# A change to a kernel

A Trainium2 kernel in raw Bass. Each change is traced through the code before it is run; then its result is given, and at the end why.

## The inputs

From the reference program:

~~~python
D_MODEL = 1024
BATCH = 1
SEQ = 256
DEPTH = 2
N_MIXERS = 4
N_PER_MIXER = tuple((DEPTH - m + N_MIXERS - 1) // N_MIXERS for m in range(N_MIXERS))
PLE_DIM = 256
ROPE_THETA = 10000.0
EPS = 1e-6
Q_BLOCK = 128
D_FF = (-((-8 * D_MODEL) // 3) + 255) // 256 * 256
GLA_HEADS = 4
GLA_DK = D_MODEL // 2
GLA_DV = D_MODEL
GLA_HK = GLA_DK // GLA_HEADS
GLA_HV = GLA_DV // GLA_HEADS
GLA_RANK = 16
GLA_TAU = 16.0
GLA_CHUNK = 64
GLA_IN = 2 * GLA_DK + 2 * GLA_DV + 2 * GLA_RANK
DIFF_HEAD_DIM = 64
DIFF_HEADS = D_MODEL // (2 * DIFF_HEAD_DIM)
DIFF_IN = 3 * D_MODEL
SSD_D_INNER = 2 * D_MODEL
SSD_HEAD_DIM = 64
SSD_HEADS = SSD_D_INNER // SSD_HEAD_DIM
SSD_GROUPS = 8
SSD_STATE = 128
SSD_CONV = 5
SSD_CHUNK = 128
SSD_CONV_DIM = SSD_D_INNER + 2 * SSD_GROUPS * SSD_STATE
SSD_IN = SSD_D_INNER + SSD_CONV_DIM + 2 * SSD_HEADS
DIL_PAIRS = ((128, 1), (512, 4), (2048, 16))
DIL_GROUPS = len(DIL_PAIRS)
DIL_HEADS = 16
DIL_HEAD_DIM = 64
DIL_WIDTH = DIL_HEADS * DIL_HEAD_DIM
def setup_inputs(seed=0):
    out = dict(first_inputs(seed))
    for name, value in second_inputs(seed + 1).items():
        if name != "x":
            out[name + "_2"] = value
    return out
def setup_inputs(seed=0):
    import zlib
    import numpy as np
    out = dict(_drawn_inputs(seed))
    spreads = {}
    factors = {'ple_norm': 4.369,
     'gla_b_gate_f': 8.0,
     'gla_b_gate_b': 8.0,
     'diff_lam_q1': 4.683,
     'diff_lam_k1': 6.922,
     'diff_lam_q2': 3.745,
     'diff_lam_k2': 6.36,
     'norm_g_2': 4.069,
     'q_norm_g_2': 8.0,
     'k_norm_g_2': 8.0}
    for name, (base, spread) in spreads.items():
        noise = np.random.default_rng([zlib.crc32(name.encode()), seed]).standard_normal(out[name].shape)
        drawn = base * np.exp(spread * noise) if base else spread * noise
        out[name] = jnp.asarray(drawn.astype(out[name].dtype))
    for name, factor in factors.items():
        out[name] = (out[name] * factor).astype(out[name].dtype)
    return out
~~~

## The kernel

This version passes the check below. Parts that the changes do not touch are left out, as marked.

~~~python
import math
from contextlib import ExitStack
import numpy as np
import concourse.bass as bass
from concourse import mybir
from concourse.alu_op_type import AluOpType as ALU
F32 = mybir.dt.float32
F32R = mybir.dt.float32r
U32 = mybir.dt.uint32
ACT = mybir.ActivationFunctionType
AXX = mybir.AxisListType.X
P = 128
SEQ, D = 256, 1024
TT = SEQ // P
KT = D // P
NW = 512
# ... lines 17 to 19 left out
FT = FF // 256
# ... lines 21 to 25 left out
GLA_H, GLA_HK, GLA_HV, GLA_C, GLA_R = 4, 128, 256, 64, 16
# ... lines 27 to 159 left out
K_ID, K_TRI, K_MASK, K_COS, K_SIN, K_DIST, N_CONST = 0, 128, 384, 640, 768, 896, 896 + 384
R_GQ, R_GK, R_LAM, N_ROWS = 0, 128, 256, 512
T_BANKS = (4, 5, 6, 7)
# ... lines 163 to 168 left out
class Count:
    def __init__(self, sem):
        self.sem, self.value = sem, {}
    def up(self, name, by=1):
        self.value[name] = self.value.get(name, 0) + by
        return self.value[name]
    def wait(self, eng, name, value):
        if value > 0:
            eng.wait_ge(self.sem(name), value)
def build(nc, stream, x, p, cols_d, rows_d, consts_d, wgate_d, out):
    ctx = ExitStack()
    with ctx:
# ... lines 181 to 183 left out
        def sem(name):
            if name not in sems:
                sems[name] = ctx.enter_context(nc.semaphore(name))
            return sems[name]
        bank = [ctx.enter_context(nc.psum_tensor(f"bank{b}", [P, NW], F32)) for b in range(8)]
# ... lines 189 to 194 left out
        X = (sb("x_hi", [P, KT, SEQ], F32R), sb("x_lo", [P, KT, SEQ], F32R))
# ... lines 196 to 208 left out
        ident = consts[:, K_ID:K_ID + P]
# ... lines 210 to 231 left out
        edges = kD[:, 1, 0:NW + GLA_C]
# ... lines 233 to 290 left out
        mpT = sb("mb_pT", [P, 4, 3 * P], scope=s)
        mgain = sb("mb_gain", [P, 2], scope=s)
        mss = sb("mb_ss", [P, 3, TT * 8], scope=s)
        mstat = sb("mb_stat", [P, 2, 4], scope=s)
        msum = sb("mb_sum", [P, TT, MB_H], scope=s)
        mrec = sb("mb_rec", [P, TT, MB_H], scope=s)
        s.close()
        O_BANK = (4, 7, 4, 7)
        X_BANK = (4, 5)
        S_BANK = ((4, 5), (6, 7))
        GLA_EDGE = (0, 3)
        DF_Y_BANK = (7, 7, 4, 5)
        DF_T_BANK, DF_SPLIT = (7, 6), 6
        def p_parts(n, k):
            return p_tok[:, n, :, :].rearrange("p t n -> p (t n)")\
                .rearrange("p (i t j b) -> p j t i b", i=P // B, t=TT, j=2)[:, k]
        def h_parts(kt, t):
            return hland[:, :, :].rearrange("p i (k t b) -> p i k t b", k=4, t=TT)[:, :, kt, t, :]
# ... lines 309 to 328 left out
        s_dram = nc.dram_tensor("residual_blocks", (len(PIECES), P, NW), F32, kind="Internal").ap()
        ffn_dram = nc.dram_tensor("ffn_blocks", (2 * FT, P, NW), F32, kind="Internal").ap()
        block = ctx.enter_context(nc.Block())
        def layer(n):
            return (FFN_IN0, FFN_OUT0, PLE0) if n == 0 else (FFN_IN1, FFN_OUT1, PLE1)
# ... lines 334 to 342 stand in the diff
            for g in range(4):
                at = slice(g // 2 * GLA_K, (g // 2 + 1) * GLA_K)
                sp.dma_start(wg[32 * g:32 * g + GLA_R, :], wgate_d[g // 2 * GLA_R:(g // 2 + 1) * GLA_R, at])\
                    .then_inc(sem("wg_in"), 16)
                sp.dma_start(wg[32 * g + GLA_R:32 * g + GLA_R + 1, :], wgate_d[32:33, at]).then_inc(sem("wg_in"), 16)
# ... lines 348 to 366 left out
            def middle(n, tin):
                for t in range(FT):
# ... lines 369 to 372 left out
                    c.up(f"ffn_out{par}", 16)
# ... lines 374 to 466 left out
        def _(pool):
            c = Count(sem)
            def step(ins):
                ins.then_inc(sem("pool_step"), 1)
                c.wait(pool, "pool_step", c.up("pool_step"))
# ... lines 472 to 498 left out
            step(nc.gpsimd.memset(ident, 0.0))
            nc.gpsimd.affine_select(ident, ident, pattern=[[-1, P]], compare_op=ALU.not_equal, fill=1.0, base=0,
                                    channel_multiplier=1).then_inc(sem("ident"), 1)
            nc.gpsimd.memset(neg_half[:, :], -0.5).then_inc(sem("pool_step"), 1)
            c.wait(pool, "pool_step", c.up("pool_step"))
            row_norm(0)
            for hd in range(GLA_H):
                pool.wait_ge(sem("gla_sq"), TT * (hd + 1))
                both = slice(hd, TT * GLA_H, GLA_H)
# ... lines 508 to 521 left out
            for _, what, arg in df_order("pool"):
                if what == "sums":
                    for k in range(TT):
                        at = slice(k * 8, (k + 1) * 8)
# ... lines 526 to 567 left out
        def _(act):
# ... lines 569 to 578 left out
            def lhs_hi(dst, gain, banks, kt0=None):
                kt0 = 2 * (banks[0] - T_BANKS[0]) if kt0 is None else kt0
                for n, b in enumerate(banks):
                    c.wait(act, "lhs_filled", c.up("lhs_filled"))
                    kt = kt0 + 2 * n
                    for k in range(2):
                        scale = 1.0 if gain is None else gain(kt + k)
                        last = A(dst[0][:, kt + k, :], bank[b][:, k * SEQ:(k + 1) * SEQ], ACT.Copy, scale=scale)
                    last.then_inc(sem("lhs_hi"), 1)
            def norm_gain(j):
                return lambda kt: cols[:, C_NORM + j * KT + kt:C_NORM + j * KT + kt + 1]
            def pair_hi(gain, dst, name, kt0):
                q = slot(name)
                act.wait_ge(sem(f"g_land{q}"), 16 * turn(name))
                for k in range(2):
                    A(dst[0][:, kt0 + k, :].rearrange("p (t i b) -> p t i b", t=TT, b=B),
                      landed(name).rearrange("p i (k t b) -> p k t i b", k=2, t=TT)[:, k], ACT.Copy,
                      scale=gain(kt0 + k)).then_inc(sem("g_hi"), 1)
            def mixer_lhs(j, dst, out):
                split_to(END[out + 4] - 1 + AHEAD + 1)
                lhs_hi(dst, norm_gain(j), (4,))
                squares(j, 0)
                pair_hi(norm_gain(j), dst, f"mix{(j - 1) // 3} h1", 2)
# ... lines 602 to 604 left out
            def second_hi(j, dst, name, base):
                split_to(base + 8)
                for q in range(2):
                    pair_hi(norm_gain(j), dst, f"{name} q{q}", 4 + 2 * q)
# ... lines 609 to 613 left out
            def square(j, half, t):
# ... lines 615 to 617 left out
                c.up("stats")
            def next_lhs(j, dst, tile):
                first = tile + 1
                split_to(END[first] + 2 + AHEAD)
                lhs_hi(dst, norm_gain(j), (4,))
                squares(j, 0)
                split_to(END[first + 1] + 1 + AHEAD)
                pair_hi(norm_gain(j), dst, "mb h1", 2)
                squares(j, 1)
                second_hi(j, dst, "mb", END[first + 1])
            def evacuate(tile, j, dst, width, signal, func=ACT.Copy, scale=None):
                act.wait_ge(sem("rstd"), j + 1)
                c.wait(act, "w_used", done_at(tile))
                for t in range(TT):
                    A(dst(t), bank[2 * (tile % 2) + t][:, 0:width], func,
                      scale=(scale if scale is not None else rstd[:, j, :])[:, t:t + 1]).then_inc(sem(signal), 1)
# ... lines 634 to 643 left out
            A(whi[:, 1, 0:NW], raw[:, 1, 0:NW], ACT.Copy).then_inc(sem("w_hi_first"), 1)
            act.wait_ge(sem("raw1"), 16)
            A(whi[:, 1, NW:], raw[:, 1, NW:], ACT.Copy).then_inc(sem("w_hi"), 1)
            act.wait_ge(sem("raw0"), 16)
            A(wz[:, :, 0, :], raw[:, 0, 0:Z_COLS].rearrange("p (k n) -> p k n", k=KT), ACT.Copy)\
# ... lines 649 to 655 stand in the diff
                split_to(n + 2)
# ... lines 657 to 662 stand in the diff
                if t == 3:
                    act.wait_ge(sem("gla_in"), 4)
                if t % 2 == 1:
                    evacuate(GLA_IN + t, 0, lambda k: gv[:, k, half], NW, "gla_in")
                else:
                    evacuate(GLA_IN + t, 0, lambda k: gr[:, k, half], NW, "gla_in", func=ACT.Silu)
            for u, step, arg in gla_order("act"):
# ... lines 670 to 692 left out
                elif step == "out":
                    act.wait_ge(sem("gla_head"), arg + 1)
                    for t in range(TT):
# ... lines 696 to 698 left out
                        c.up("gla_sq")
                elif step == "yhi":
                    pair_hi(gla_gain, Y, f"gla{arg // 2} q{arg % 2}", 2 * arg)
            def ffn(n, src):
# ... lines 703 to 705 left out
                def tile(t):
                    split_to(done_at(t) + AHEAD)
                    c.wait(act, "w_used", done_at(t))
                    for k in range(TT):
                        A(sg[:, (t - tin) % 2, k, :], bank[2 * (t % 2) + k][:, 0:256], ACT.Silu,
                          scale=rstd[:, j, k:k + 1]).then_inc(sem("ffn_silu"), 1)
                        c.up("ffn_silu")
# ... lines 713 to 727 left out
                for kt in range(4):
                    A(src[0][:, kt, :].rearrange("p (t i b) -> p t i b", t=TT, b=B),
                      hland[:, :, :].rearrange("p i (k t b) -> p k t i b", k=4, t=TT)[:, kt], ACT.Copy,
                      scale=norm_gain(j)(kt)).then_inc(sem("h_hi"), 1)
# ... lines 732 to 734 left out
                pair_hi(norm_gain(j), src, f"ple{n} q0", 4)
                pair_hi(norm_gain(j), src, f"ple{n} q1", 6)
                A(spare[:, n:n + 1], cols[:, 0:1], ACT.Sigmoid)
                act.wait_ge(sem("rstd"), j + 1)
                for half in range(2):
# ... lines 740 to 748 left out
                    if half == 0:
                        split_to(END[t + 2] + 2 + AHEAD)
                        squares(j + 1, 0)
                        for k in range(TT):
                            act.wait_ge(sem(f"g_land{k}"), 16 * turn(f"gate{n} t{k}"))
                            for kt in range(4):
                                last = A((Y if src is X else X)[0][:, kt, k * P:(k + 1) * P].rearrange("p (i b) -> p i b", b=B),
                                         sland[:, k, :, kt * B:(kt + 1) * B], ACT.Copy, scale=norm_gain(j + 1)(kt))
# ... lines 757 to 759 left out
                if n == 0:
                    lhs_hi(Y, norm_gain(j + 1), (6,))
                squares(j + 1, 1)
                if n == 0:
                    split_to(END[DF_IN] + 2 + AHEAD)
                    pair_hi(norm_gain(j + 1), Y, "df q1", 6)
                if n == 1:
                    second_hi(j + 1, X, "cv", END[CV_IN] - 1)
            ffn(0, X)
# ... lines 769 to 786 left out
            def df_exp(hd):
                if DF_P_AFTER[hd] is not None:
# ... lines 789 to 819 left out
            for u, step, arg in df_order("act"):
# ... lines 821 to 834 left out
                elif step == "pair":
                    lhs_hi(X, lambda kt: cols[:, C_DF:C_DF + 1], (DF_Y_BANK[arg],), 2 * arg)
            ffn(1, Y)
            def conv_tile(t):
                split_to(done_at(t) + (3 if t == CV_IN else AHEAD))
                c.wait(act, "w_used", done_at(t))
                for k in range(TT):
# ... lines 842 to 845 left out
                    c.up("cv_act")
# ... lines 847 to 849 left out
            next_lhs(7, X, CV_OUT)
            def mb_tile(t):
                m = MB_QK.index(t) if t in MB_QK else None
                if m is not None:
# ... lines 854 to 916 left out
        def _(dve):
# ... lines 918 to 920 left out
            def split_to(end):
                for u in range(pos[0], min(end, UNITS)):
                    c.wait(dve, "w_hi", u + 1)
                    V.tensor_tensor(wlo[:, u % SLOTS, :], raw[:, u % SLOTS, :],
                                    whi[:, u % RING, :].bitcast(F32), ALU.subtract).then_inc(sem("w_lo"), 1)
                pos[0] = max(pos[0], min(end, UNITS))
            def lhs_lo(dst, gain, banks, kt0=None):
                kt0 = 2 * (banks[0] - T_BANKS[0]) if kt0 is None else kt0
                for n, b in enumerate(banks):
                    c.wait(dve, "lhs_hi", c.up("lhs_hi"))
                    kt = kt0 + 2 * n
                    if gain is None:
                        V.tensor_tensor(dst[1][:, kt:kt + 2, :], bank[b][:, :].rearrange("p (k s) -> p k s", k=2),
                                        dst[0][:, kt:kt + 2, :].bitcast(F32), ALU.subtract)\
                            .then_inc(sem("lhs"), 1)
                        continue
                    for k in range(2):
                        last = V.scalar_tensor_tensor(dst[1][:, kt + k, :], bank[b][:, k * SEQ:(k + 1) * SEQ],
                                                      gain(kt + k), dst[0][:, kt + k, :].bitcast(F32),
                                                      ALU.mult, ALU.subtract)
                    last.then_inc(sem("lhs"), 1)
            def norm_gain(j):
                return lambda kt: cols[:, C_NORM + j * KT + kt:C_NORM + j * KT + kt + 1]
            def residual(tile, half, end=None):
                end = END[tile + 1] if end is None else end
# ... lines 946 to 950 left out
            def pair_blk(name, news, kt0, first, src=h):
                if turn(name) > 1:
                    dve.wait_ge(sem(f"g_out{slot(name)}"), 16 * (turn(name) - 1))
                for t in range(TT):
                    if first:
                        dve.wait_ge(sem("h_new"), news + t + 1)
                    at = slice(kt0 * P, (kt0 + 2) * P)
# ... lines 958 to 960 left out
            def pair_lo(gain, dst, name, kt0):
                n = piece(name)
                for k in range(2):
                    kt = kt0 + k
                    dve.wait_ge(sem("g_hi"), 2 * n + k + 1)
                    for t in range(TT):
                        at = slice(t * P, (t + 1) * P)
                        part = landed(name).rearrange("p i (k t b) -> p k t i b", k=2, t=TT)[:, k, t]
                        last = V.scalar_tensor_tensor(dst[1][:, kt, at].rearrange("p (i b) -> p i b", b=B), part,
                                                      gain(kt),
                                                      dst[0][:, kt, at].bitcast(F32).rearrange("p (i b) -> p i b", b=B),
                                                      ALU.mult, ALU.subtract)
# ... lines 973 to 976 left out
            def second_lo(j, dst, name, base):
                split_to(base + 8)
                for q in range(2):
                    pair_lo(norm_gain(j), dst, f"{name} q{q}", 4 + 2 * q)
                dve.wait_ge(sem("g_lhs"), piece(f"{name} q1") + 1)
            def parts_out(out, j, dst):
# ... lines 983 to 985 left out
                lhs_lo(dst, norm_gain(j), (4,))
                residual(out + 3, 1)
                name, news = f"mix{(j - 1) // 3}", 4 * (j - 1) + 2
                pair_blk(name + " q0", news, 4, True)
                pair_lo(norm_gain(j), dst, name + " h1", 2)
# ... lines 991 to 1004 stand in the diff
                                  ident[part:part + 32, part + d * GLA_R:part + (d + 1) * GLA_R].unsqueeze(1)
                                  .to_broadcast([32, TT, GLA_R])).then_inc(sem("gla_spread"), 1)
# ... lines 1007 to 1014 stand in the diff
                lhs_lo(X, norm_gain(0), (T_BANKS[n],))
                if n == 0:
                    dve.wait_ge(sem("w_hi"), 1)
                    V.tensor_tensor(wlo[:, 1, :], raw[:, 1, :], whi[:, 1, :].bitcast(F32), ALU.subtract)\
                        .then_inc(sem("w_lo"), 1)
                    pos[0] = 2
                    dve.wait_ge(sem("w_hi"), 2)
                    V.tensor_tensor(wz[:, :, 1, :], raw[:, 0, 0:Z_COLS].rearrange("p (k n) -> p k n", k=KT),
                                    wz[:, :, 0, :].bitcast(F32), ALU.subtract).then_inc(sem("w_lo"), 1)
# ... lines 1024 to 1026 left out
            def gla_grown(d):
# ... lines 1028 to 1031 left out
                edge = GLA_C - 1 if d == 0 else 0
                V.tensor_copy(decay[:, d, :], grown[d][0].rearrange("p (a i) -> p a i", i=GLA_C)[:, :, edge])\
# ... lines 1034 to 1036 left out
                for ch, at in (((0, 1), (0, 1)), ((1, 3), (2, 4))) if d == 0 else (((3, 4), (3, 4)), ((1, 3), (0, 2))):
                    V.tensor_tensor(s4[:, :, at[0]:at[1], :], k4[:, :, ch[0]:ch[1], :],
                                    decays(d)[:, :, ch[0]:ch[1]].unsqueeze(3).to_broadcast([P, GLA_H, ch[1] - ch[0], GLA_C]),
                                    ALU.mult).then_inc(sem("gla_kD"), 1)
                dve.wait_ge(sem("gla_kD"), 3 * d + 1)
                V.tensor_tensor(s4[:, :, 1 + d, :], s4[:, :, 3 * d, :],
                                decays(d)[:, :, 1 + d].unsqueeze(2).to_broadcast([P, GLA_H, GLA_C]), ALU.mult)\
                    .then_inc(sem("gla_kD"), 1)
            def gla_far(d):
# ... lines 1046 to 1050 left out
                V.tensor_tensor(f4[:, :, 1 - at, :], q4[:, :, far, :],
                                decays(d)[:, :, near].unsqueeze(2).to_broadcast([P, GLA_H, GLA_C]), ALU.mult)\
                    .then_inc(sem("gla_qEE"), 1)
            def gla_probs(t):
                if t == 0:
                    dve.wait_ge(sem("gla_gated"), 6)
                    dve.wait_ge(sem("consts_in"), 16)
                    V.memset(consts[GLA_C:P, K_MASK + P:K_MASK + P + GLA_C], 1.0).then_inc(sem("gla_mask"), 1)
# ... lines 1059 to 1067 left out
            def gla_y(hd):
                dve.wait_ge(sem("gla_rstd"), hd + 1)
                dve.wait_ge(sem("gla_in"), 8 + 4 * (hd // 2))
                for t in range(TT):
                    at = slice(hd * GLA_HV, (hd + 1) * GLA_HV)
# ... lines 1073 to 1075 left out
            for u, step, arg in gla_order("dve"):
                split_to(u + 1 if step in ("zT", "z4") else u + AHEAD - 2 if step == "tile" else u + AHEAD)
                if step == "zT":
                    dve.wait_ge(sem("rstd"), 1)
                    for t in range(TT):
                        V.tensor_scalar(gtmp[:, t, 0:P], ident, rstd[:, 0, t:t + 1], None, ALU.mult)\
# ... lines 1082 to 1101 left out
                elif step == "gates":
                    for g in range(4):
                        dve.wait_ge(sem("gla_pre"), g + 1)
                        V.tensor_scalar(gtmp[:, g, :].bitcast(U32), bank[T_BANKS[g]][:, :].bitcast(U32), 0x80000000, None,
                                        ALU.bitwise_or).then_inc(sem("gla_abs"), 1)
                elif step == "ln":
                    for g in (2 * arg, 2 * arg + 1):
                        dve.wait_ge(sem("gla_ln"), g + 1)
# ... lines 1110 to 1116 stand in the diff
                        if arg:
                            run, held = run[:, ::-1], held[:, ::-1]
                        V.tensor_tensor_scan(run, held, run, 0.0, ALU.mult, ALU.add).then_inc(sem("gla_cum"), 1)
                elif step == "cumulate":
                    gla_grown(arg)
# ... lines 1122 to 1131 left out
            parts_out(GLA_OUT, 1, X)
            def ffn(n, src):
                tin, tout, tple = layer(n)
                j = 3 * n + 1
                def product(t):
                    split_to(done_at(t) + AHEAD)
                    for k in range(TT):
                        c.wait(dve, "ffn_silu", c.up("ffn_silu"))
# ... lines 1140 to 1144 left out
                        c.up("ffn_mid")
                    blocks(t)
                def blocks(t):
# ... lines 1148 to 1153 left out
                    c.up(f"ffn_out{par}", 16)
# ... lines 1155 to 1160 left out
                def parts(t, kt, at):
# ... lines 1162 to 1166 left out
                    c.wait(dve, f"ffn_land{par}", c.up(f"ffn_land{par}", 16))
                    V.tensor_scalar(rows_of(0), src_ap, 1.0, None, ALU.mult).then_inc(sem("ffn_hi"), 1)
                    c.wait(dve, "ffn_hi", c.up("ffn_hi"))
                    V.tensor_tensor(rows_of(1), src_ap, rows_of(0).bitcast(F32), ALU.subtract)\
# ... lines 1171 to 1182 left out
                for k in range(2):
                    dve.wait_ge(sem("pT_hi"), 2 * n + k + 1)
                    V.tensor_tensor(PT[1][:, k, :].rearrange("p (t i b) -> p t i b", t=TT, b=B), p_parts(n, k),
                                    PT[0][:, k, :].bitcast(F32).rearrange("p (t i b) -> p t i b", t=TT, b=B),
                                    ALU.subtract).then_inc(sem("pT"), 1)
# ... lines 1188 to 1194 left out
                for kt in range(4):
                    dve.wait_ge(sem("h_hi"), 4 * n + kt + 1)
                    for t in range(TT):
                        at = slice(t * P, (t + 1) * P)
                        last = V.scalar_tensor_tensor(src[1][:, kt, at].rearrange("p (i b) -> p i b", b=B), h_parts(kt, t),
                                                      norm_gain(j)(kt),
                                                      src[0][:, kt, at].bitcast(F32).rearrange("p (i b) -> p i b", b=B),
                                                      ALU.mult, ALU.subtract)
# ... lines 1203 to 1216 left out
                pair_lo(norm_gain(j), src, f"ple{n} q0", 4)
                pair_lo(norm_gain(j), src, f"ple{n} q1", 6)
                for half in range(2):
# ... lines 1220 to 1235 left out
                    dst = Y if src is X else X
                    if half == 0:
                        split_to(END[t + 2] + 2 + AHEAD)
                        for k in range(TT):
                            for kt in range(4):
                                dve.wait_ge(sem("g_hi"), 2 * piece(f"gate{n} t{k}") + kt // 2 + 1)
                                at = slice(k * P, (k + 1) * P)
                                last = V.scalar_tensor_tensor(dst[1][:, kt, at].rearrange("p (i b) -> p i b", b=B),
                                                              sland[:, k, :, kt * B:(kt + 1) * B], norm_gain(j + 1)(kt),
                                                              dst[0][:, kt, at].bitcast(F32).rearrange("p (i b) -> p i b", b=B),
                                                              ALU.mult, ALU.subtract)
                                if k == 1 and kt % 2 == 1:
                                    last.then_inc(sem("g_lhs"), 1)
                    elif n == 0:
                        pair_blk("df q1", 12 * n + 10, 6, True)
                        split_to(END[DF_IN] + AHEAD)
                        lhs_lo(dst, norm_gain(j + 1), (6,))
                        split_to(END[DF_IN] + 2 + AHEAD)
                        pair_lo(norm_gain(j + 1), dst, "df q1", 6)
# ... lines 1255 to 1257 left out
            ffn(0, X)
# ... lines 1259 to 1299 left out
            def df_lambda():
                dve.wait_ge(sem("df_lamexp"), 1)
                V.tensor_tensor(lam[:, 4:5], lam[:, 3:4], lam[:, 2:3], ALU.subtract).then_inc(sem("df_lam"), 1)
                dve.wait_ge(sem("df_lam"), 3)
                V.tensor_scalar(lam[:, 5:6], lam[:, 4:5], LAMBDA_INIT, None, ALU.subtract).then_inc(sem("df_lam"), 1)
# ... lines 1305 to 1365 left out
            def conv_product(t):
                split_to(done_at(t) + (3 if t == CV_IN else AHEAD))
                for k in range(TT):
                    c.wait(dve, "cv_act", c.up("cv_act"))
# ... lines 1370 to 1382 left out
            def conv_parts(t, blk, at, last=False):
# ... lines 1384 to 1389 left out
                else:
                    c.wait(dve, f"cv_land{par}", c.up(f"cv_land{par}", 16))
# ... lines 1392 to 1394 left out
                def step(ins):
                    ins.then_inc(sem("cv_step"), 1)
                    c.wait(dve, "cv_step", c.up("cv_step"))
# ... lines 1398 to 1406 left out
                V.tensor_tensor(Y[1][:, bass.ds(blk, 1), :], cc[:, 3, :].unsqueeze(1),
                                Y[0][:, bass.ds(blk, 1), :].bitcast(F32), ALU.subtract).then_inc(sem("cv_lhs"), 1)
# ... lines 1409 to 1464 left out
            def mb_y(g):
# ... lines 1466 to 1471 left out
                for k in range(2):
                    at = slice(k * SEQ, (k + 1) * SEQ)
# ... lines 1474 to 1476 left out
            def mb_ylo(g):
                for k in (2 * g, 2 * g + 1):
                    dve.wait_ge(sem("mb_yhi"), k + 1)
                    V.tensor_tensor(Y[1][:, k, :], moT[:, k, :], Y[0][:, k, :].bitcast(F32), ALU.subtract)\
# ... lines 1481 to 1506 left out
                dve.wait_ge(sem("last"), n + 1)
# ... lines 1508 to 1510 left out
        def _(pe):
            c = Count(sem)
            T = nc.tensor
            free = {}
            def place(w, u):
                return u % (RING if w is whi else SLOTS)
            def claim(b):
                if b in free:
                    c.wait(pe, *free[b])
            UPPER = {"lhs": ("lhs_hi", 1), "mb_lhs": ("mb_yhi", 1), "cv_lhs": ("cv_step", 6), "ffn_lhs": ("ffn_hi", 1)}
            def product(tile, lhs, signal, kt0=0, need=None, hooks=(), beside=None, part=None,
                        only=None, at=None, turned=False, inside=None, pair=None):
                pair = 2 * (tile % 2) if pair is None else pair
                hooks = dict(hooks)
                n = TILES[tile]
                for k in range(n) if only is None else (only,):
                    u = END[tile] + k if at is None else at
                    if beside is not None:
# ... lines 1529 to 1534 left out
                    fresh = None if need is None else need[kt0 // 2 + k]
                    upper = None if fresh is None else fresh[2] if len(fresh) == 3 else \
                        (UPPER[fresh[0]][0], UPPER[fresh[0]][1] * fresh[1]) if fresh[0] in UPPER else None
                    if u == 1:
                        pe.wait_ge(sem("x_first"), 1)
                        pe.wait_ge(sem("w_hi_first"), 1)
                    elif upper is not None:
                        c.wait(pe, *upper)
                    elif fresh is not None:
# ... lines 1544 to 1547 left out
                    if turned:
                        turned_unit(u, pair, k, kt0 + 2 * k, lhs, upper, fresh, n, inside)
                        continue
                    if u == UNITS - 1:
                        last_unit(u, pair, k, kt0 + 2 * k, lhs, n)
# ... lines 1553 to 1555 left out
                    for turn, (t, kk, i) in enumerate(order):
# ... lines 1557 to 1559 left out
                        if turn == 8 and upper is not None:
                            c.wait(pe, *fresh[:2])
                        kt = kt0 + 2 * k + kk
                        last = T.matmul(bank[pair + t][:, :],
                                        lhs[a][:, kt, t * P:(t + 1) * P],
# ... lines 1565 to 1568 left out
                if signal is not None:
                    for t in range(TT):
                        free[pair + t] = (signal, c.up(signal))
            def last_unit(u, pair, k, kt, lhs, n):
                c.wait(pe, "w_lo", u + 1)
                for m, (t, lo, hi) in enumerate(LAST):
# ... lines 1575 to 1577 left out
                    for kk in range(2):
                        for i, a, w in ((0, 0, whi), (1, 0, wlo), (2, 1, whi)):
                            last = T.matmul(bank[b][:, 0:hi - lo], lhs[a][:, kt + kk, t * P:(t + 1) * P],
                                            w[:, place(w, u), kk * NW + lo:kk * NW + hi],
                                            start=t == 1 and kk == i == 0, stop=kk == 1 and i == 2)
                    last.then_inc(sem("last"), 1)
            def turned_unit(u, pair, k, kt, lhs, upper, fresh, n, inside):
                for i, a, w in ((0, 0, whi), (2, 1, whi), (1, 0, wlo)):
                    if i == 2 and inside is not None:
                        inside(u)
                    if i == 2 and upper is not None:
# ... lines 1589 to 1591 left out
                    for kk in range(2):
# ... lines 1593 to 1595 left out
                        for hd in range(GLA_H):
                            last = T.matmul(bank[pair + hd // 2][:, hd % 2 * SEQ:(hd % 2 + 1) * SEQ],
                                            w[:, place(w, u), kk * NW + hd * P:kk * NW + (hd + 1) * P], lhs[a][:, kt + kk, :],
# ... lines 1599 to 1601 left out
            def lhs_T(src, banks, kt0=None):
                need = []
                kt0 = 2 * (banks[0] - T_BANKS[0]) if kt0 is None else kt0
                for n, b in enumerate(banks):
                    claim(b)
                    for k in range(2):
                        for t in range(TT):
                            kt = kt0 + 2 * n + k
                            last = T.transpose(bank[b][:, k * SEQ + t * P:k * SEQ + (t + 1) * P],
                                               src[:, t, kt * P:(kt + 1) * P], ident)
                    last.then_inc(sem("lhs_filled"), 1)
                    free[b] = ("lhs", c.up("lhs"))
                    need.append(free[b])
                return need
# ... lines 1616 to 1619 left out
            def first_tiles(tile, lhs, signal, need, beside=None):
                for n, (t, k) in enumerate(order_of(tile)):
                    product(tile + t, lhs, signal if k == 3 else None, need=need if t == 0 else None,
# ... lines 1623 to 1626 left out
            def parts(tile, lhs, need, beside, version=None):
                got = []
                for n, (t, k) in enumerate(((0, 0), (1, 0), (0, 1), (1, 1))):
                    product(tile + t, lhs, None, part=0, need=need if t == 0 else None, beside=beside,
                            only=k, at=END[tile] + n)
                for t in range(2):
                    hooks = [(1, lambda: got.extend(h_T(0, version)))] if version and t == 1 else ()
                    product(tile + 2 + t, lhs, "h_new", kt0=4, part=1, need=need if t == 0 else None, beside=beside,
                            hooks=hooks)
                return got
            def chained(tile, lhs, signal, version, need=None, hooks=()):
                got = []
                product(tile, lhs, signal, need=need, hooks=hooks)
                product(tile + 1, lhs, signal, hooks=[(2, lambda: got.extend(h_T(0, version)))])
                return got
            pe.wait_ge(sem("warm"), 1)
            for n in range(WARM):
                last = T.matmul(bank[1][:, 0:SEQ], warm[:, 0:P], warm[:, :], start=True, stop=True)
            last.then_inc(sem("w_used"), 1)
            pe.wait_ge(sem("ident"), 1)
# ... lines 1647 to 1653 stand in the diff
            def z_product():
                claim(6)
                pe.wait_ge(sem("w_lo"), 2)
                pe.wait_ge(sem("lhs"), KT // 2)
                for kt in range(KT):
                    for a in range(2):
                        last = T.matmul(bank[6][0:4 * GLA_R, 0:SEQ], wz[:, kt, :, :].rearrange("p i n -> p (i n)"),
                                        X[a][:, kt, :], start=kt == a == 0, stop=kt == KT - 1 and a == 1)
                last.then_inc(sem("gla_z_filled"), 1)
                free[6] = ("gla_zT", 1)
            def z_factors():
                pe.wait_ge(sem("gla_diag"), 3)
                claim(4)
                for t in range(TT):
                    last = T.matmul(bank[4][:, t * P:(t + 1) * P], gtmp[:, 2, 0:P],
                                    gtmp[:, t, 0:P], start=True, stop=True)
                last.then_inc(sem("gla_factors"), 1)
                free[4] = ("gla_zT", 1)
# ... lines 1672 to 1678 stand in the diff
                free[5] = ("gla_z4", 1)
            def pre_gates():
                pe.wait_ge(sem("gla_z4"), 1)
                pe.wait_ge(sem("wg_in"), 8 * 16)
                for g in range(4):
                    claim(T_BANKS[g])
                for k in range(2):
                    for g in range(4):
                        r, hd = slice(32 * g, 32 * g + GLA_R + 1), 2 * (g % 2) + k
                        last = T.matmul(bank[T_BANKS[g]][:, k * SEQ:(k + 1) * SEQ], wg[r, hd * P:(hd + 1) * P], zR[r, :],
                                        start=True, stop=True)
                        if k == 1:
                            last.then_inc(sem("gla_pre"), 1)
                            free[T_BANKS[g]] = ("gla_la", g + 1)
            def gla_cross(d):
# ... lines 1694 to 1697 left out
                for hd in range(GLA_H):
                    last = T.matmul(bank[b][:, hd * P:(hd + 1) * P], kD[:, d, hd * SEQ + GLA_C:hd * SEQ + 3 * GLA_C],
                                    qEE[:, d, hd * P:(hd + 1) * P], start=True, stop=True)
                last.then_inc(sem("gla_cross_filled"), 1)
                free[b] = ("gla_cross", d + 1)
            def gla_scores(t):
                pe.wait_ge(sem("gla_gated"), 6)
                for d in range(2):
                    claim(S_BANK[t][d])
                    for hd in range(GLA_H):
                        for half in range(2):
                            at = slice(hd * SEQ + t * P + half * GLA_C, hd * SEQ + t * P + (half + 1) * GLA_C)
                            to = hd * P + half * GLA_C
                            T.matmul(bank[S_BANK[t][d]][half * GLA_C:(half + 1) * GLA_C, to:to + GLA_C],
                                     kE[:, d, at], qE[:, d, at], start=True, stop=True, skip_group_check=True)
                pe.wait_ge(sem("gla_kD"), 6)
                for hd in range(GLA_H):
                    for d in range(2):
                        key, query = d * GLA_C, (1 - d) * GLA_C
                        k0 = hd * SEQ + GLA_EDGE[t] * GLA_C
                        q0 = hd * SEQ + t * P + query
                        last = T.matmul(bank[S_BANK[t][d]][key:key + GLA_C, hd * P + query:hd * P + query + GLA_C],
                                        kD[:, d, k0:k0 + GLA_C], qE[:, d, q0:q0 + GLA_C],
                                        start=True, stop=True, skip_group_check=True)
                        if hd == GLA_H - 1:
                            last.then_inc(sem("gla_scores"), 1)
                            free[S_BANK[t][d]] = ("gla_probs", TT * t + d + 1)
            def gla_o(hd):
# ... lines 1726 to 1730 left out
                for t in range(TT):
                    at = slice(t * GLA_HV, (t + 1) * GLA_HV)
                    T.matmul(bank[b][:, at], probs[:, t, hd * P:(hd + 1) * P],
# ... lines 1734 to 1736 left out
                    last = T.matmul(bank[b][:, at], cross[:, 1 - t, hd * P:(hd + 1) * P],
                                    gv[:, 1 - t, hd * GLA_HV:(hd + 1) * GLA_HV], start=False, stop=True)
                last.then_inc(sem("gla_head"), 1)
                free[b] = ("gla_y", 2 * hd + 2)
# ... lines 1741 to 1759 left out
            product(GLA_IN + 1, X, "gla_in", need=need, beside=gla_beside, turned=True,
                    inside=lambda u: x_T(u) if u < KT // 2 else None)
            product(GLA_IN + 2, X, "gla_in", beside=gla_beside, turned=True)
            for t in range(3, 7):
                product(GLA_IN + t, X, "gla_in", beside=gla_beside)
            got = parts(GLA_OUT, Y, gla_halves, gla_beside, 1)
            def ffn(n, src, got):
                tin, tout, tple = layer(n)
                other = Y if src is X else X
# ... lines 1769 to 1773 left out
                need = [("ffn_lhs", FT * n + k + 1) for k in range(FT)]
                product(tout, M, "h_new", need=need)
# ... lines 1776 to 1778 left out
                for at, (t, k) in enumerate(GATE_ORDER):
                    product(tple + t, PT if t else src, "ple_gated" if t else "ple_sig" if k == 3 else None,
                            need=[("pT", 2 * (n + 1))] if t else more2, only=k, at=END[tple] + at)
# ... lines 1782 to 1786 left out
                c.up("h_new", 4)
                return half1
            half = ffn(0, X, got)
            def df_T(n):
# ... lines 1791 to 1796 left out
                for k in range(2):
                    for tt in range(TT):
                        last = T.transpose(bank[at][:, k * SEQ + tt * P:k * SEQ + (tt + 1) * P],
                                           dtok[:, t % 2, tt, (2 * b + k) * P:(2 * b + k + 1) * P], ident)
                last.then_inc(sem("df_T_filled"), 1)
                free[at] = ("df_T", n + 1 + (n >= DF_SPLIT))
            def df_scores(hd):
# ... lines 1804 to 1807 left out
                for q in range(TT):
                    for m in range(2):
                        r = slice(m * DF_HD, (m + 1) * DF_HD)
                        last = T.matmul(bank[DF_S_BANKS[hd][m]][:, q * SEQ:(q + 1) * SEQ], dT[r, 0, hd, q * P:(q + 1) * P],
                                        dT[r, 1, hd, :], start=True, stop=True)
                        if q == TT - 1:
                            last.then_inc(sem("df_scores"), 1)
                            free[DF_S_BANKS[hd][m]] = ("df_exp", 4 * hd + 2 * (m + 1))
            def df_aT(hd):
                pe.wait_ge(sem("df_a"), TT * (hd + 1))
                claim(6)
                for k in range(TT):
                    for q in range(TT):
                        last = T.transpose(bank[6][:, k * SEQ + q * P:k * SEQ + (q + 1) * P],
                                           DF_P[hd][:, 0, q, k * P:(k + 1) * P], ident)
                last.then_inc(sem("df_aT_filled"), 1)
                free[6] = ("df_aT", hd + 1)
            def df_av(hd):
# ... lines 1826 to 1829 left out
                if hd % 2 == 0:
                    claim(b)
                    free[b] = ("df_o", hd // 2 + 1)
                for q in range(TT):
                    for k in range(TT):
                        last = T.matmul(bank[b][:, q * SEQ + (hd % 2) * P:q * SEQ + (hd % 2 + 1) * P],
# ... lines 1836 to 1860 left out
            half = ffn(1, Y, parts(DF_OUT, X, df_pairs, df_beside, 4))
            def cv_T(t):
                b = T_BANKS[(t - CV_IN) % 2]
                c.wait(pe, "cv_prod", TT * (t - CV_IN + 1))
                claim(b)
                for m in range(2):
                    for tt in range(TT):
                        last = T.transpose(bank[b][:, m * SEQ + tt * P:m * SEQ + (tt + 1) * P],
                                           cprod[:, (t - CV_IN) % 2, m, tt, :], ident)
# ... lines 1870 to 1981 left out
def _constants():
    i = np.arange(P)
    same = (i[:, None] // GLA_C) == (i[None, :] // GLA_C)
    up = same & (i[:, None] <= i[None, :])
# ... lines 1986 to 2035 left out
~~~

## The check

Each version is built for the chip and then run in the instruction-level simulator with its race detector on. The run must end, and the outputs must be finite and agree with the reference within bounds. A version can fail by a data race, a semaphore race, a deadlock, NaN or inf, wrong values, a read of memory that it has not written, or a refusal by the build. The simulator fills memory that was never written with NaN and refuses most reads of bytes that still belong to an earlier tile. The race detector takes semaphore waits and drains, with what follows from them, as order. Queue order serves between TensorE's matmuls and transposes, except in the row-tile case below; on another engine it does not order a compute instruction's write after an earlier compute instruction's read, whatever the distance. It also counts as data races, when nothing orders them, two engines on one PSUM bank and 32-partition quadrant, reads included; two matmuls from different row tiles of one tiling mode into one bank and quadrant; and two Pool instructions in which different Q7 cores both read or both write the same 16 partitions, the cores being counted from each operand's start partition. A wait on an engine's compute instruction covers its earlier compute instructions. Most reads of SBUF or PSUM bytes last written under another tensor's name are refused, padding included.

## Change 1, to the kernel above

~~~diff
--- before.py
+++ after.py
@@ -334,9 +334,11 @@
         @block.sync
         def _(sp):
             for n in range(KT // 2):
-                at = slice(2 * n * P, 2 * (n + 1) * P)
+                at = slice(2 * n * P, 2 * (n + 1) * P) if n else slice(0, P)
                 sp.dma_start(h[:, :, at], x[:, at].rearrange("(t p) d -> p t d", p=P)).then_inc(sem(f"x_in{n}"), 16)
                 if n == 0:
+                    sp.dma_start(h[:, :, P:2 * P], x[:, P:2 * P].rearrange("(t p) d -> p t d", p=P))\
+                        .then_inc(sem("x_in0b"), 16)
                     sp.dma_start(cols[:, :], cols_d).then_inc(sem("cols_in"), 16)
                 elif n < PACE - 1:
                     sp.dma_start(raw[:, n + 1, :], stream[n + 1]).then_inc(sem(f"raw{n + 1}"), 16)
@@ -649,7 +651,7 @@
                 .then_inc(sem("w_hi"), 1)
             pos[0] = 2
             act.wait_ge(sem("cols_in"), 16)
-            c.up("lhs_filled")
+            c.up("lhs_filled", 2)
             for n in range(1, KT // 2):
                 split_to(n + 2 if n < 3 else n + 1)
                 lhs_hi(X, norm_gain(0), (T_BANKS[n],))
@@ -657,6 +659,7 @@
                 if n < 3:
                     for k in (2 * n - 2, 2 * n - 1):
                         act.wait_ge(sem(f"x_in{k}"), 16)
+                    act.wait_ge(sem("x_in0b"), 16)
                     squares(0, n - 1)
             def gla_tile(t):
                 half = slice((t - 3) // 2 * NW, ((t - 3) // 2 + 1) * NW)
@@ -991,14 +994,13 @@
                 pair_blk(name + " q1", news, 6, False)
                 second_lo(j, dst, f"mix{(j - 1) // 3}", END[out + 4])
             V.memset(warm[:, :], 0.0).then_inc(sem("warm"), 1)
-            V.memset(edges, 1.0).then_inc(sem("gla_edges"), 1)
+            V.memset(edges, 1.0).then_inc(sem("gla_spread"), 1)
             V.memset(zT[4 * GLA_R:4 * GLA_R + 1, :], 1.0).then_inc(sem("gla_ones"), 1)
             V.memset(spread[:, :], 0.0).then_inc(sem("gla_spread"), 1)
             V.memset(gtmp[:, 2, 0:P], 1.0).then_inc(sem("gla_diag"), 1)
-            dve.wait_ge(sem("gla_edges"), 1)
-            V.memset(edges.rearrange("p (a i) -> p a i", i=GLA_C)[:, :, 0:1], 0.0).then_inc(sem("gla_edges"), 1)
+            dve.wait_ge(sem("gla_spread"), 2)
+            V.memset(edges.rearrange("p (a i) -> p a i", i=GLA_C)[:, :, 0:1], 0.0).then_inc(sem("gla_spread"), 1)
             dve.wait_ge(sem("ident"), 1)
-            dve.wait_ge(sem("gla_spread"), 1)
             for part in (0, 32):
                 for d in range(2):
                     V.tensor_copy(spread[part:part + 32, d * 64:(d + 1) * 64].rearrange("p (t n) -> p t n", t=TT)[:, :, 0:GLA_R],
@@ -1007,8 +1009,8 @@
             V.memset(spread[4 * GLA_R:4 * GLA_R + 1, :].rearrange("p (g n) -> p g n", g=4)[:, :, GLA_R:GLA_R + 1], 1.0)\
                 .then_inc(sem("gla_spread"), 1)
             dve.wait_ge(sem("cols_in"), 16)
-            dve.wait_ge(sem("lhs_filled"), 1)
             for k in range(2):
+                dve.wait_ge(sem("lhs_filled"), k + 1)
                 V.tensor_scalar(X[0][:, k, :], bank[T_BANKS[0]][:, k * SEQ:(k + 1) * SEQ], norm_gain(0)(k), None,
                                 ALU.mult).then_inc(sem(("x_first", "lhs_hi")[k]), 1)
             for n in range(KT // 2):
@@ -1110,7 +1112,7 @@
                         V.scalar_tensor_tensor(la4[:, g, :], bank[T_BANKS[g]][:, :], 0.0, gtmp[:, g, :],
                                                ALU.min, ALU.subtract).then_inc(sem("gla_la"), 1)
                 elif step == "sums":
-                    dve.wait_ge(sem("gla_edges"), 2)
+                    dve.wait_ge(sem("gla_spread"), 8)
                     for g in (2 * arg, 2 * arg + 1):
                         dve.wait_ge(sem("gla_la"), g + 1)
                         run, held = la4[:, g, :], edges[:, arg:arg + NW]
@@ -1647,7 +1649,14 @@
             def x_T(n):
                 pe.wait_ge(sem(f"x_in{n}"), 16)
                 return lhs_T(h, (T_BANKS[n],))
-            need = x_T(0)
+            for k in range(2):
+                pe.wait_ge(sem(("x_in0", "x_in0b")[k]), 16)
+                for t in range(TT):
+                    last = T.transpose(bank[T_BANKS[0]][:, k * SEQ + t * P:k * SEQ + (t + 1) * P],
+                                       h[:, t, k * P:(k + 1) * P], ident)
+                last.then_inc(sem("lhs_filled"), 1)
+            free[T_BANKS[0]] = ("lhs", c.up("lhs"))
+            need = [free[T_BANKS[0]]]
             for n in range(KEEP):
                 T.matmul(bank[1][:, 0:SEQ], warm[:, 0:P], warm[:, :], start=True, stop=True)
             need += [("lhs", n + 1) for n in range(1, KT // 2)]
@@ -1672,7 +1681,7 @@
             def z_spread():
                 pe.wait_ge(sem("gla_zT"), 1)
                 pe.wait_ge(sem("gla_ones"), 1)
-                pe.wait_ge(sem("gla_spread"), 6)
+                pe.wait_ge(sem("gla_spread"), 8)
                 claim(5)
                 T.matmul(bank[5][:, 0:SEQ], spread[:, :], zT[:, :], start=True, stop=True)\
                     .then_inc(sem("gla_z4_filled"), 1)
~~~

### Trace

1. The diff, in order.
 - Sync: piece 0 of x shrinks to columns 0:128 of `h` on `x_in0`. A second DMA brings columns 128:256 on a new semaphore `x_in0b`.
 - ScalarE: `c.up("lhs_filled")` becomes `c.up("lhs_filled", 2)`. A wait on `x_in0b` is added before `squares(0, n - 1)`.
 - VectorE setup: both `edges` memsets now count on `gla_spread` instead of `gla_edges`, with one wait for 2.
 - VectorE: the wait for `lhs_filled` moves into the `k` loop as `k + 1`. It guards reads of bank 4 into `X[0]`.
 - VectorE "sums": waits for `gla_spread` 8 instead of `gla_edges` 2.
 - TensorE: `x_T(0)` becomes an inline loop with two waits and two increments of `lhs_filled`, on bank 4.
 - TensorE `z_spread`: waits for `gla_spread` 8 instead of 6.

2. Loads. For n = 0, `at = slice(0, P)`, so the first DMA writes `h[:, 0:2, 0:128]` and raises `x_in0` to 16. The second writes `h[:, 0:2, 128:256]` and raises `x_in0b` to 16. For n = 1, `at` is 256:512, and for n = 3 it is 768:1024. Together they cover 0:1024 with no overlap. Each semaphore has one DMA, so a full 16 means that the data landed, as the Trainium skill's DMA page says. The SBUF side takes its partitions from the leading dim p. Nothing wrong here.

3. Who reads columns 128:256 first? TensorE does, at k = 1: `pe.wait_ge(sem(("x_in0", "x_in0b")[k]), 16)` picks `x_in0b`, then the transpose reads `h[:, t, 128:256]`. ScalarE's squares read `h` at n = 1 after `x_in0`, `x_in1` and the added `x_in0b`. At n = 2 the same wait is already met. Later residual work on `h` follows `w_used` from TensorE, whose queue passed the `x_in0b` wait earlier. These reads are covered.

4. `lhs_filled` counts. TensorE raises it to 1 after the k = 0 transposes and to 2 after k = 1. `x_T(1)` raises it to 3, `x_T(2)` to 4 and `x_T(3)` to 5. ScalarE starts its count at 2, so `lhs_hi(X, norm_gain(0), (T_BANKS[1],))` waits for 3, and the last of the loop (n = 3) waits for 5. The counts match, and later calls are shifted equally by the counter. VectorE's `lhs_lo` counts on `lhs_hi`, whose first increment still comes from the k = 1 `tensor_scalar`. No deadlock comes from this.

5. `lhs` count. `free[T_BANKS[0]] = ("lhs", c.up("lhs"))` gives ("lhs", 1), the tuple that `lhs_T` would have returned in `need`. The following `need += ...` extends it with 2, 3 and 4. The missing `claim(4)` matters only if bank 4 was used before; the printed warm-up matmuls use bank 1, so nothing printed is skipped.

6. `gla_spread` counts. `edges` memset: 1. `spread` memset: 2. The wait for 2 covers both, so the strided zero memset over `edges` and the writes over `spread` come after them. The zero memset gives 3. The loop over `part` in (0, 32) and `d` in (0, 1) gives four copies: 4, 5, 6, 7. The memset of row 64 gives 8. The old total was 1 + 4 + 1 = 6, which agrees with the old constant, and the new total of 8 agrees with both new waits.

7. Could different increments meet the wait for 2? All eight come from VectorE, whose queue the Trainium skill calls strict FIFO, and the third increment is behind the wait itself. The wait for 8 needs every increment. No semaphore race. The `edges` read in "sums" is covered by 8, which includes the third increment. The copies write partitions 0:64 and the last memset writes partition 64, so they are disjoint.

8. Bank 4 in the new overlap. TensorE order: transposes of k = 0 for t = 0, 1 into `bank[4][:, 0:128]` and `bank[4][:, 128:256]`, then `lhs_filled` = 1. Then comes a wait on `x_in0b` only, then transposes into `bank[4][:, 256:384]` and `bank[4][:, 384:512]`, then `lhs_filled` = 2.
 VectorE order: `dve.wait_ge(sem("lhs_filled"), k + 1)` with k = 0 waits for 1, then `V.tensor_scalar(X[0][:, 0, :], bank[T_BANKS[0]][:, 0:SEQ], ...)` reads bank 4 on all 128 partitions and raises `x_first`.
 Question: does anything put that read before TensorE's k = 1 writes, or after them?

9. Candidate orders. Read after the writes would need `lhs_filled` 2, but k = 0 waits only for 1. Writes after the read would need TensorE to wait for `x_first`. Its first printed wait for `x_first` is in `product` at `u == 1`, later in the queue than the inline loop. The wait between the two transpose groups is on `x_in0b`, incremented by a DMA that waits on nothing from VectorE. The `cols_in`, `ident` and earlier VectorE waits add no edge from this read to TensorE. So the pair is unordered.

10. Do the different columns save it? Columns 0:256 and 256:512 are disjoint bytes, but `bank[b]` is [128, 512] fp32, one 2 KiB bank. The Trainium skill's PSUM page says that a TensorE write and a VectorE read in one bank and quadrant collide even at disjoint columns, and that the guard must be by bank and quadrant. Both accesses span all four quadrants. The detector counts this as a data race. In the old code VectorE waited for the single `lhs_filled` that followed all four transposes, so the overlap did not exist.

11. Remaining places. VectorE's k = 1 read waits for 2 and follows all four transposes. Later reuse of bank 4 goes through `claim` on ("lhs", 1), which `lhs_lo` raises after both reads. The transposes of `x_T(1)` go to bank 5, a different bank. Legality of operands is unchanged, since the same transposes and the same `tensor_scalar` are used.

12. Weighing. Counts, loads and the `gla_spread` merge all close. One fault remains: TensorE's k = 1 transposes into bank 4 against VectorE's k = 0 read of bank 4, with no edge either way on any schedule. It lies at the very start of the kernel, before any value could reach an output. The forecast is a data race by PSUM bank conflict.

Verdict before the run: it fails with a data race (chance of passing: 4 in 100).

### Result

The version failed with a data race.

~~~text
PsumBankConflict: PSUM bank conflict (core 0): DVE READ(bank4) and the earlier PE WRITE(bank4) both use PSUM bank 4, partitions 0-31, and nothing orders them: the earlier instruction is PE instruction #8 and engine DVE is only synchronized with PE instructions through #6.
Prior Instruction I-5074 :  PE Matmult out=[dt.float32@bank4_set+384:[[512, 128], [1, 128]]] in=[dt.float32@consts_set:[[1280, 128], [1, 128]], dt.float32@h_set+1152:[[2048, 128], [1, 128]]] start_tensor_calc=True stop_tensor_calc=True is_transpose=True tile_size=(128, 128) tile_position=(0, 0)  update:S[lhs_filled]++1
Current Instruction I-3037 : DVE TensorScalarPtr wait:S[lhs_filled]>=1 out=[dt.float32r@x_hi_set:[[2048, 128], [1, 256]]] in=[dt.float32@bank4_set:[[512, 128], [1, 256]], dt.float32@cols_set:[[93, 128], [1, 1]]] op0=AluOpType.mult reverse0=False op1=AluOpType.bypass reverse1=False apply_transpose=False is_tensor_scalar_addr=False is_scalar_tensor_tensor=False is_tensor_tensor_scan=False negate_second_output=False  update:S[x_first]++1
~~~

## Trying a fix

Steps 8 to 10 found it: I-5074 writes bank4 at +384 as PE instruction #8 and raises `lhs_filled` to 2, while I-3037 waits only for 1, which covers PE through #6. The read at `k` = 0 has to wait for 2.

~~~diff
--- before.py
+++ after.py
@@ -1010,6 +1010,6 @@
                 .then_inc(sem("gla_spread"), 1)
             dve.wait_ge(sem("cols_in"), 16)
+            dve.wait_ge(sem("lhs_filled"), 2)
             for k in range(2):
-                dve.wait_ge(sem("lhs_filled"), k + 1)
                 V.tensor_scalar(X[0][:, k, :], bank[T_BANKS[0]][:, k * SEQ:(k + 1) * SEQ], norm_gain(0)(k), None,
                                 ALU.mult).then_inc(sem(("x_first", "lhs_hi")[k]), 1)
~~~

Both reads of bank 4 now follow all four transposes, and TensorE can still transpose the first columns before `x_in0b` lands. The increments to 1 and 2 depend on nothing from VectorE, so the wait brings no deadlock, and every count stays. The remaining risk is a left-out line that waits for `gla_edges` or reads columns 128:256 of `h` behind `x_in0` alone. Nothing printed does either, so a pass is likely. Chance of passing: 91 in 100.

The patched version passed the check.

The pass confirms that the order behind `lhs_filled` 2 closes the simulator's conflict; it proves no other hunk alone, and the patched version was not run on a chip. The patch cures the fault and gives up the early first read; the split load stays. A TensorE wait for `x_first` before the second transposes would also order the pair. "depend on nothing from VectorE" is false: TensorE first waits for `warm`, raised by VectorE's already queued first memset.

## Why change 1 failed

The deciding rule is in the check's text and on the PSUM page that step 10 names: two engines on one bank and 32-partition quadrant with nothing to order them conflict, even at disjoint columns.

A chip would be exposed too (not run): the page measures TensorE-write against VectorE-read collisions as `PSUM_COLLISION` with wrong read data when the accesses coincide.

The trace in hindsight. The forecast before the first run was right, and steps 8 to 10 decided it; they hold. The recounts hold: `lhs_filled` goes 1, 2, then 3 to 5, and `gla_spread` reaches 2 + 1 + 4 + 1 = 8 against the old 1 + 4 + 1 = 6. Step 3's remarks on the squares and the later residual work rest on left-out bodies. The failing run does not settle the counts and the `gla_spread` merge. The patched version, which leaves them as they are, passed with them in the simulator, though no run tested them alone.

To carry over. When one completion signal over a PSUM bank is split so that a reader starts earlier, check whether the writer goes on in the same bank and quadrants; disjoint columns do not separate the accesses of two engines, so they need an order between them.
